# A change to a kernel

A Trainium2 kernel in raw Bass. Each change is traced through the code before it is run; then its result is given, and at the end why.

## The inputs

From the reference program:

~~~python
D_MODEL = 1024
BATCH = 1
SEQ = 256
DEPTH = 2
CTX_LEN = 256
GRID_W = 64
GLA_HEADS = 4
GLA_KEY = D_MODEL // 2
GLA_VAL = D_MODEL
GLA_DK = GLA_KEY // GLA_HEADS
GLA_DV = GLA_VAL // GLA_HEADS
GLA_GATE_RANK = 16
GLA_TAU = 16.0
GLA_CHUNK = 64
MLA_HEADS = D_MODEL // 128
MLA_Q_RANK = 3 * D_MODEL // 8
MLA_KV_RANK = D_MODEL // 4
MLA_NOPE = 128
MLA_ROPE = 64
MLA_V = 128
MLA_SCALE = (MLA_NOPE + MLA_ROPE) ** -0.5
ROPE_F = MLA_ROPE // 4
ROPE_BASE = 10000.0
Q_BLOCK = 128
CONV_CH = D_MODEL
CONV_WIDTH = 31
D_FF = 128 * ((8 * D_MODEL // 3 + 127) // 128)
FFN_CONV_WIDTH = 3
DN_ALPHA = (2.0 * DEPTH) ** 0.25
DN_BETA = (8.0 * DEPTH) ** -0.25
NORM_EPS = 1e-6
IN_SPLITS = (GLA_KEY, GLA_KEY, GLA_VAL, GLA_VAL, GLA_GATE_RANK, GLA_GATE_RANK,
             MLA_Q_RANK, MLA_KV_RANK, MLA_ROPE, 2 * CONV_CH, 3 * D_MODEL)
N_IN = sum(IN_SPLITS)
N_MIXERS = 4
HEAD_DIM = 64
N_HEADS = D_MODEL // HEAD_DIM
ROT_DIM = HEAD_DIM // 4
ROPE_THETA = 500000.0
N_HEADS_DIL = 8
def setup_inputs(seed=0):
    out = dict(first_inputs(seed))
    for name, value in second_inputs(seed + 1).items():
        if name != "x":
            out[name + "_2"] = value
    return out
def setup_inputs(seed=0):
    import zlib
    import numpy as np
    out = dict(_drawn_inputs(seed))
    spreads = {}
    factors = {'ctx': 7.696,
     'c_ctx': 4.781,
     'b_ada': 5.178,
     'b_in': 8.0,
     'gla_wa_f': 8.0,
     'gla_ba_f': 8.0,
     'gla_wa_b': 8.0,
     'gla_ba_b': 8.0,
     'gla_norm_g': 8.0,
     'mla_q_norm': 8.0,
     'mla_kv_norm': 8.0,
     'mla_wuq': 8.0,
     'mla_wukv': 3.214,
     'mla_wo': 2.933,
     'conv_db': 8.0,
     'conv_ln_g': 8.0,
     'conv_ln_b': 8.0,
     'ffn_db': 8.0,
     'g_ple_2': 7.563}
    for name, (base, spread) in spreads.items():
        noise = np.random.default_rng([zlib.crc32(name.encode()), seed]).standard_normal(out[name].shape)
        drawn = base * np.exp(spread * noise) if base else spread * noise
        out[name] = __import__('jax').numpy.asarray(drawn.astype(out[name].dtype))
    for name, factor in factors.items():
        out[name] = (out[name] * factor).astype(out[name].dtype)
    return out
~~~

## The kernel

This version passes the check below. Parts that the changes do not touch are left out, as marked.

~~~python
import math
from contextlib import ExitStack
import numpy as np
import concourse.bass as bass
from concourse import mybir
F32 = mybir.dt.float32
F32R = mybir.dt.float32r
U8 = mybir.dt.uint8
I32 = mybir.dt.int32
ALU = mybir.AluOpType
ACT = mybir.ActivationFunctionType
AX = mybir.AxisListType.X
# ... lines 13 to 36 left out
C_Q, C_K, C_V, C_R, C_GR, C_CQ, C_CKV, C_KR, C_CA, C_CG, C_BG = (
    0, 512, 1024, 2048, 3072, 3104, 3488, 3744, 3808, 4832, 5856)
def shape_constants():
    i = np.arange(P)
    cols, at = ([], []), {}
    def add(name, m, late=0):
        at[name] = (late, sum(c.shape[1] for c in cols[late]), m.shape[1])
# ... lines 44 to 67 left out
    masks = []
    for s in LEVELS:
        same = (i[:, None] // (2 * s)) == (i[None, :] // (2 * s))
        late = (i // s) % 2 == 1
        masks += [same & ~late[:, None] & late[None, :], same & late[:, None] & ~late[None, :]]
# ... lines 73 to 83 left out
    return (np.concatenate(cols[0], 1), np.concatenate(cols[1], 1),
            np.concatenate(masks, 1).astype(np.float32), at)
def vector_rows(a):
# ... lines 87 to 89 left out
    for l in range(2):
        b = a["b_in"][l]
        for name, c0, n in (("bq", C_Q, 512), ("bk", C_K, 512), ("br", C_R, 1024), ("bcq", C_CQ, 384),
# ... lines 93 to 107 left out
class Plan:
    def __init__(self):
# ... lines 110 to 115 left out
        self.units, self.unit_at, self.split_after = [], {}, {}
# ... lines 117 to 130 left out
    def tiles(self, name, n):
        self.reserve(name, n)
        for j in range(n):
            self.place(self.first[name] + j)
    def gemm(self, name, chunks, split=lambda i: False, after=lambda j: None, done=0, total=0):
        if not done:
            self.reserve(name, total or sum(ends for _, ends in chunks))
            self.chunk0[name] = len(self.chunk_at)
        t = self.first[name] + done
        for i, (loads, ends) in enumerate(chunks):
            c = len(self.loads)
            if split(i):
                for j in range(ends):
                    self.unit_at[t + j] = len(self.units)
                    self.units.append((t + j, c, j))
                self.split_after[c] = len(self.units)
            self.loads.append(loads)
            self.chunk_at.append(None)
            for j in range(ends):
                self.place(t)
                t += 1
                if j == ends - 1:
                    self.chunk_at[c] = self.signals["gemm"]
                after(j)
            if not ends:
                self.signals["gemm"] += 1
                self.chunk_at[c] = self.signals["gemm"]
# ... lines 158 to 182 left out
def build(nc, a, consts, late_consts, masks, const_at, out):
    W = a
    base = (nc.sbuf_base + 63) // 64 * 64
    limit = nc.sbuf_usable_end
    def new(name, shape, at, dt=F32):
        size = (int(np.prod(shape[1:])) * (1 if dt == U8 else 4) + 63) // 64 * 64
        assert at + size <= limit, (name, at + size - limit)
        return nc.alloc_sbuf_tensor_at(name, list(shape), dt, offset=at), at + size
# ... lines 191 to 198 left out
    for name, ap in rows:
        where[name] = r0
        n, did = ap.shape[0], 0
# ... lines 202 to 212 left out
    RAW, CN, MK, VEC, MOD, CT, SC, RSC, GR, ST, TA, td_at = area(
        at, ("wring", [P, RING, CHUNK]), ("consts", [P, consts.shape[1]]), ("level_masks", [P, masks.shape[1]], U8),
        ("vectors", [P, NG * P]), ("mod", [P, 2, 48, 2]), ("c_cols", [P, 2, KD]), ("silu_c", [P, KD, 2]), ("row_scale", [P, 4]),
        ("gate_rank", [P, 512]), ("stats", [P, 2, 4]), ("tmp_act", [P, 4, 512]))
    TD, t_at = area(td_at, ("tmp_dve", [P, 4, 512]))
# ... lines 218 to 251 left out
    MOL, MOH, _ = area(s_at, ("mla_out_lo", [P, KD, 512], F32R), ("mla_out_hi", [P, KD, 512], F32R))
    XD = nc.dram_tensor("x_kept", (P, KD * 512), F32).ap()
    def weight_slot(name, hi_at, lo_at):
        return [area(at, (f"{name}_{part}", [P, KD, P], F32R))[0][:, :, :]
                for part, at in (("hi", hi_at), ("lo", lo_at))]
    SLOTS = {0: (WH[:, 0, :, :], WL[:, 0, :, :]), 1: (WH[:, 1, :, :], WL[:, 1, :, :]),
             12: (WH1[:, 0, :, :], WL1[:, 0, :, :]), 13: (WH1[:, 1, :, :], WL1[:, 1, :, :])}
    for name, slot_no, hi_at, lo_at in (
            ("conv_gate_w0", 3, s_at + 34816, s_at + 38912), ("conv_gate_w1", 4, s_at + 43008, s_at + 47104),
            ("branch_w0", 6, base + 57344, base + 61440), ("branch_w1", 7, td_at + 4096, td_at - 8192),
            ("mix_out_w", 8, base + 49152, base + 53248), ("up_w0", 9, s_at + 24576, s_at + 28672),
            ("up_w1", 10, s_at + 32768, s_at + 36864), ("up_w2", 11, s_at + 40960, s_at + 45056)):
        SLOTS[slot_no] = weight_slot(name, hi_at, lo_at)
    OVERLAP = {0: (0, 6, 8), 1: (1, 6, 8)}
    QK, V2, C2, PTK, P2, CS, SN, _ = area(
        s_at, ("b2_qk", [P, 24, SEQ]), ("b2_v", [P, 2, 1536]), ("late_consts", [P, late_consts.shape[1]]),
        ("ple_t", [P, 2, SEQ]), ("ple_rows", [P, 2, SEQ]), ("b2_cos", [P, SEQ]), ("b2_sin", [P, SEQ]))
    HN, _ = area(s_at, ("ff_h", [P, 16, 512], F32R))
    Y, SQ2, _ = area(g_at, ("b2_y", [P, KD, SEQ]), ("b2_sq", [P, KD, SEQ]))
    PW, _ = area(b_at + KD * 1024, ("ple_add", [P, KD, SEQ]))
    B2, _ = area(b_at, ("b2_operand", [P, KD, SEQ]))
    ZS, _ = area(td_at - 8192, ("stick_z", [P, 2, 2, 384]))
    LF, _ = area(td_at, ("stick_failures", [P, 2, 2, 384]))
    XS, _ = area(t_at, ("stick_arg", [P, 2, 2, 384]))
    PD, _ = area(t_at, ("dil_probs", [P, 2, 768]))
    PDT, _ = area(g_at, ("dil_probs_t", [P, 2, 768]))
    NH, NL, _ = area(base + KD * 4096, ("narrow_hi", [P, 4, KD, P], F32R), ("narrow_lo", [P, 4, KD, P], F32R))
    AN, _ = area(base + KD * 2048, ("operand_narrow", [P, KD, 512], F32R))
    PS = nc.alloc_psum_tensor("banks", [P, BANKS, 512], F32)
    RS, RSP, EPSC = GR[:, 0:SEQ], GR[:, SEQ:512], RSC[:, 2:3]
    def hidden_lo(m):
        if m < 16:
            return LOB[:, m, :]
        return LOS[:, m - 16, :] if m < 19 else LOT[:, m - 19, :] if m < 21 else LOG[:, 0, :]
    def unit_slot(u):
        first, branch, mix_out, up, late = (pl.unit_at[pl.first[name]] for name in ("co0.0", "co0.1", "wout0", "up0", "co1.0"))
        for l, end in enumerate((first, late)):
            if key_units(l) <= u < end:
                return (0, 1, 12, 13)[(u - key_units(l)) % 4]
        if u >= late:
            v = u - late
            return 3 + v if v < 2 else 6 + v % 2 if v < 32 else 9 + v % 2
        if u < branch:
            return 3 + u - first
        if u < mix_out:
            return 6 + (u - branch) % 2
        if u < up:
# ... lines 299 to 304 stand in the diff
        t = pl.units[u][0]
        for l in range(2):
            v = pl.first[f"v{l}"]
            if v <= t < v + 8:
                return t + 1 - (t - v) % 2
        return t
    def unit_before(u):
        s = unit_slot(u)
        return max((v for v in range(u) if unit_slot(v) in OVERLAP.get(s, (s,))), default=None)
    def unit_parts(u):
        return SLOTS[unit_slot(u)]
    def conv_tile(m):
        return (m + 5) % KD
    def key_halves(l, m):
        return KH[:, m, :], KL[:, m, :]
    def query_halves(l, m):
        return KH[:, m, 0:toks(l)], KL[:, m, 0:toks(l)]
    def mix_halves(l, m):
        return (AN[:, m, SEQ:512], AN[:, m, 0:SEQ]) if l else (MXH[:, m, :], MXL[:, m, :])
    def conv_halves(l, m):
        return (COL[:, m, SEQ:512], COL[:, m, 0:SEQ]) if l else (COH[:, conv_tile(m), :], COL[:, m, :])
    def mla_halves(l, h):
        return (COH[:, h, SEQ:512], COH[:, h, 0:SEQ]) if l else (MOH[:, h, :], MOL[:, h, :])
    def out_halves(l, m):
        return (GLO[:, m, SEQ:512], GLO[:, m, 0:SEQ]) if l else (AH[:, m, :], GLO[:, m, :])
    def low_on_pool(v):
        first = pl.narrow_first["sqk"]
        return v >= first + 4 and v % 2 == 1
    def low_made(v):
        return (ev("narrow_lo_pool") if low_on_pool(v) else ev("narrow_lo"),
                sum(low_on_pool(i) == low_on_pool(v) for i in range(v + 1)))
    def cn(name, n0=0, n=None):
        late, c0, w = const_at[name]
        return (C2 if late else CN)[:, c0 + n0:c0 + (w if n is None else n0 + n)]
    def vec(name, m=0, n=1):
        return VEC[:, where[name] + m:where[name] + m + n]
    pl = Plan()
    def cols_chunk(w, c0, n=256):
        kt = w.shape[0] // P
        return [((0, kt, n), w.rearrange("(t p) n -> p t n", p=P)[:, :, c0:c0 + n])]
    def cols_phase(name, w, c0, n, split=True):
        ch = []
        for c in range(0, n, 256):
            k = min(256, n - c)
            ch.append((cols_chunk(w, c0 + c, k), k // P))
        pl.gemm(name, ch, lambda i: split)
    def value_phase(name, w, c0s, ends=2, split=True):
        pl.gemm(name, [(cols_chunk(w, c0), ends) for c0 in c0s], lambda i: split)
    def branch_phase(name, wo, win, c0, halves=range(KD)):
        for h in halves:
            pl.gemm(f"{name}.{h}", [(cols_chunk(wo if h % 2 else win, (0 if h % 2 else c0) + h // 2 * 256), 2)],
# ... lines 356 to 389 left out
    for l in range(2):
        win = W["w_in"][l]
        window[l] = [[] for _ in range(16 * len(sets[l]))]
        gap = 2 * len(sets[l])
        for m in range(KD):
            window[l][gap * m + 1 - l].append(("a", m))
            window[l][gap * m + 2 - l].insert(0, ("g", m))
        if l == 0:
            for n in range(3, 32, 6):
                window[0][n] = [("ada",), ("ada",)] + window[0][n]
                window[0][n + 3].append(("ada",))
    mixer_gemm, mixer_side = {0: (0, 1, 2), 1: (0, 1, 2, 3)}, (4, 5, 6, 7)
    def gla_tiles(l):
        pl.on("side", *mixer_side)
        for c0 in sets[l]:
            pl.tiles(f"ga{l}.{c0}.qk", 2)
            for i, (s, d) in enumerate(steps):
                pl.tiles(f"ga{l}.{c0}.{i}", 1 if s == P else 2)
            pl.tiles(f"go{l}.{c0}", 4)
            pl.tiles(f"gs{l}.{c0}", 2)
    def window_tiles(l):
        win = W["w_in"][l].rearrange("(t p) n -> p t n", p=P)
        for items in window[l]:
            for what, *of in items:
                pl.on("gemm", *mixer_gemm[l])
                if what == "ada":
                    ada_slot()
                elif what == "a":
                    m = of[0]
                    pl.gemm(f"conv{l}.{m}", [([(("pair", j), win[:, :, c + m * P:c + (m + 1) * P])
                                               for j, c in enumerate((C_CA, C_CG))], 2)])
    def mla_tiles(l):
        pl.on("side", *mixer_side)
        n_units = 16 * len(sets[l])
        def score_tiles(u):
            pl.on("side", *mixer_side[0:2])
            for j in range(2):
                pl.tiles(f"m{l}.s{u + j}", 1)
            pl.on("side", *mixer_side[2:4])
        score_tiles(0)
        for u in range(0, n_units, 2):
            for j in range(2):
                pl.tiles(f"m{l}.t{u + j}", 1)
            if u + 2 < n_units:
                score_tiles(u + 2)
            for j in range(2):
                pl.tiles(f"m{l}.v{u + j}", 1)
    for l in range(2):
# ... lines 438 to 450 stand in the diff
        pl.tiles(f"st{l}", 4)
        gla_tiles(l)
        window_tiles(l)
        pl.on("gemm", *mixer_gemm[l])
        for j in range(4):
            pl.gemm(f"r{l}.{j}", [(cols_chunk(win, C_R + 256 * j), 2)],
                    after=lambda j: None if l else ada_slot(j))
        branch_phase(f"wo{l}", W["gla_wo"][l], win, C_BG)
        cols_phase(f"cq{l}", win, C_CQ, 384, False)
        cols_phase(f"ckv{l}", win, C_CKV, 256, False)
        kr = win.rearrange("(t p) n -> p t n", p=P)[:, :, C_KR:C_KR + 64]
        pl.gemm(f"kr{l}", [([(("half", 0), kr), (("half", 1), kr)], 1)])
        pl.on("side", *mixer_side)
        pl.tiles(f"cs{l}", 2)
        pl.tiles(f"krr{l}", 1)
        pl.tiles(f"cln{l}", 2)
        pl.on("gemm", *mixer_gemm[l])
        branch_phase(f"co{l}", W["conv_wo"][l], win, C_BG + 2 * D, (0,))
        wuq = W["mla_wuq"][l].rearrange("(t p) (h c) -> p t h c", p=P, c=192)
        pl.gemm(f"uq{l}", [([(("uq", j), wuq[:, :, 2 * hp + j, 0:128]) for j in range(2)]
                            + [(("uqr", j), wuq[:, :, 2 * hp + j, 128:192]) for j in range(2)], 3)
                           for hp in range(4)])
        pl.on("side", *mixer_side)
        pl.tiles(f"qrr{l}", 4)
        mla_tiles(l)
        pl.on("gemm", *mixer_gemm[l])
        wukv = W["mla_wukv"][l].rearrange("(t p) (h c) -> p t h c", p=P, c=256)
        pl.gemm(f"ukv{l}", [([(("ukv", t), wukv[:, t, :, j * 128:(j + 1) * 128]) for t in range(2)], 8)
                            for j in range(2)])
        branch_phase(f"co{l}", W["conv_wo"][l], win, C_BG + 2 * D, range(1, KD))
        branch_phase(f"mo{l}", W["mla_wo"][l], win, C_BG + D, (0, 2, 4, 6, 1, 3, 5, 7))
        pl.on("gemm", *range(BANKS))
        cols_phase(f"wout{l}", W["w_out"][l], 0, D)
        pl.tiles(f"ln1_{l}", 2)
        ch = []
        for c in range(0, FF1, 256):
            ch += [(cols_chunk(W["ffn_wup"][l], c), 2), (cols_chunk(W["ffn_wup"][l], FF1 + c), 2)]
        if l == 0:
            pl.gemm("up0", ch, lambda i: True)
        else:
            pl.narrow_gemm("up1", [(loads, (1, 1)) for loads, _ in ch], "cols")
        view = W["ffn_wdown"][l].rearrange("(t p) n -> p t n", p=P)
        pl.narrow_gemm(f"down{l}", [([((0, 11, P), view[:, k:k + 11, m * P:(m + 1) * P])], (0, int(k > 0)))
                                    for m in range(KD) for k in (0, 11)], "cols")
        pl.tiles(f"ln2_{l}", 2)
    for l in range(2):
        pl.on("side", 7)
        pl.tiles(f"mpre{l}", 1)
        if l == 0:
            pl.on("gemm", *range(7))
            ws = W["w_in_sb_2"][0]
            pl.narrow_gemm("sqk", [(cols_chunk(ws, c), (1, 1)) for c in range(0, 2 * D, 256)], "cols")
            pl.narrow_gemm("sv", [(cols_chunk(ws, c), (0, 1)) for c in range(2 * D, 3 * D, 256)], "rows")
# ... lines 504 to 520 left out
            cols_phase("b2out0", W["w_out_sb_2"][0], 0, D, False)
        else:
            wd = W["w_in_dil_2"][0]
            pl.on("gemm", 0, 1, 2, 3)
            pl.narrow_gemm("dqk", [(cols_chunk(wd, g * 1536 + c), (1, 1)) for g in range(3)
# ... lines 526 to 531 left out
            pl.narrow_gemm("dv", [(cols_chunk(wd, g * 1536 + 1024 + c), (0, 1)) for g in range(3)
# ... lines 533 to 544 left out
            cols_phase("b2out1", W["w_out_dil_2"][0], 0, D, False)
# ... lines 546 to 549 left out
        for h in range(2):
            pl.on("gemm", 0, 1, 2, 3)
            pl.narrow_gemm(f"ffin{l}.{h}", [(cols_chunk(W["w_ff_in_2"][l], c), (1, 1))
# ... lines 553 to 563 left out
        pl.narrow_gemm(f"pg{l}", [(cols_chunk(W["w_ple_gate_2"][l], c), (1, 1)) for c in range(0, D, 256)], "cols")
    pl.tiles("xout", 4)
    pe_done = {"gemm": nc.alloc_semaphore("pe_done"), "side": nc.alloc_semaphore("side_done")}
# ... lines 567 to 569 left out
    def ev(name):
        if name not in events:
            events[name] = nc.alloc_semaphore(name)
        return events[name]
# ... lines 574 to 611 left out
    F, N = pl.first, pl.count
# ... lines 613 to 625 left out
        tiles = [("co", q) for q in range(2, 16)] + [("mo", m) for m in range(KD)]
# ... lines 627 to 637 left out
    def _(sp):
        for i, c in enumerate((a["c"][0], a["c_ctx"])):
            sp.dma_start(CT[:, i, :], c.rearrange("(t p) -> p t", p=P), allow_slow_non_contiguous=True).then_inc(ev("c_in"), 16)
        def small_loads(n):
# ... lines 642 to 646 left out
            if n == pl.chunk0["gr0"] + 1:
                sp.dma_start(TD.rearrange("p a n -> p (a n)")[:, 0:masks.shape[1]], masks).then_inc(ev("masks_in"), 16)
# ... lines 649 to 702 left out
    def _(pool):
# ... lines 704 to 708 left out
        for name, did, k, r in groups[0::2]:
            w = SRC[name].shape[1]
# ... lines 711 to 727 left out
    def _(pe):
# ... lines 729 to 733 left out
        def parts(t, n, ready, tokens=None):
            u = pl.unit_at[t]
# ... lines 736 to 750 left out
        def product3(t, l, halves, ready=None, n=None):
            u = pl.unit_at[t]
            pe.wait_ge(ev("w_lo"), u + 1)
            start_tile(t)
            wh, wl = unit_parts(u)
            out = bank(t, 0, n or toks(l))
            for k in range(KD):
                if ready:
                    ready(k)
                hi, lo = halves(l, k)
                pe.matmul(out, wh[:, k, :], hi, start=k == 0, stop=False)
                pe.matmul(out, wh[:, k, :], lo, start=False, stop=False)
                mm = pe.matmul(out, wl[:, k, :], hi, start=False, stop=k == KD - 1)
            mm.then_inc(*made(t))
        def value_rows(l):
            for c in range(4):
                t = F[f"v{l}"] + 2 * c
                u = pl.unit_at[t]
# ... lines 769 to 780 left out
        def branch_split(name, l, halves, event, chosen):
            for half in chosen:
                for j in range(2):
                    t = F[f"{name}{l}.{half}"] + j
                    if half % 2:
                        product3(t, l, halves,
                                 (lambda k: pe.wait_ge(ev(event), KD * l + k + 1)) if half == 1 and j == 0 else None)
                    else:
                        product3(t, l, mix_halves, (lambda k: pe.wait_ge(ev("mix_lo"), KD * l + k + 1))
# ... lines 790 to 797 left out
        def cols_a(name, n, skip=0):
            if F[name] not in pl.unit_at:
# ... lines 800 to 806 left out
        def first_tiles(n, ready, *names, idle=0):
# ... lines 808 to 810 left out
            for name, count in names:
                c = pl.chunk0[name]
                for i in range(count):
                    t = F[name] + i
                    if t in pl.unit_at:
                        u = pl.unit_at[t]
# ... lines 817 to 852 left out
        def rows_of(name, tokens):
            if F[name] in pl.unit_at:
# ... lines 855 to 1116 left out
                                           stop=jb == 1 and c0 > 0)
                        if c0 == 0:
                            for d in range(2):
                                mm = pe.matmul(o, SS[:, d, h, e * P:(e + 1) * P], E[:, d, h, :],
                                               start=False, stop=d == 1)
                    mm.then_inc(*made(t))
                for g in range(2):
                    t = F[f"gs{l}.{c0}"] + g
                    start_tile(t)
                    for h in range(2 * g, 2 * g + 2):
                        pe.wait_ge(*freed(F[f"go{l}.{c0}"] + h))
                        for e in range(2):
                            mm = pe.matmul(bank(t, (h % 2) * SEQ, (h % 2 + 1) * SEQ), cn("ones"),
                                           TA[:, h, e * SEQ:(e + 1) * SEQ], start=e == 0, stop=e == 1)
                    mm.then_inc(*made(t))
        def mla(l):
            n_units = 16 * len(sets[l])
            def scores(u):
                c0, qt = sets[l][u // 16], mla_unit(u)[1]
                nk = 512 - c0
                i = slice(c0 + qt * P, c0 + qt * P + P)
                for j in range(2):
                    t, h = F[f"m{l}.s{u + j}"], mla_unit(u + j)[0]
                    start_tile(t)
                    pe.matmul(bank(t, 0, nk), QN[:, h, i], KN[:, h, c0:512], start=True, stop=False)
                for j in range(2):
                    t, h = F[f"m{l}.s{u + j}"], mla_unit(u + j)[0]
                    r = slice(64 * j, 64 * j + 64)
                    mm = pe.matmul(bank(t, 0, nk), QR[h // 2][r, i], KR[r, c0:512], start=False, stop=True)
                mm.then_inc(made(t)[0], 2)
            scores(0)
            for u in range(0, n_units, 2):
                c0 = sets[l][u // 16]
                nk = 512 - c0
                for j in range(2):
                    counter("probs", 1)(0)
                    turn(F[f"m{l}.t{u + j}"], [PB[:, j, i * P:(i + 1) * P] for i in range(nk // P)])
                if u + 2 < n_units:
                    scores(u + 2)
                yield
                for j in range(2):
                    t, h = F[f"m{l}.v{u + j}"], mla_unit(u + j)[0]
                    pe.wait_ge(*freed(F[f"m{l}.t{u + j}"]))
                    start_tile(t)
                    for i in range(nk // P):
                        mm = pe.matmul(bank(t, 0, P), VM[:, c0 // P + i, h * P:(h + 1) * P],
                                       PT[:, j, i * P:(i + 1) * P], start=i == 0, stop=i == nk // P - 1)
                    mm.then_inc(*made(t))
# ... lines 1165 to 1170 stand in the diff
                t = F[f"z{l}"] + m
                start_tile(t)
# ... lines 1173 to 1179 stand in the diff
            value_rows(l)
            start_tile(F[f"kt{l}"])
            keep_clock(F[f"kt{l}"], 4)
            pe.wait_ge(ev("state_keys"), 2 * (l + 1))
            for d in range(2):
                for tok in range(2):
                    turn(F[f"kt{l}"] + 2 * d + tok, [E[:, d, h, tok * P:(tok + 1) * P] for h in range(4)])
            for i in range(8):
                pe.wait_ge(*freed(F[f"v{l}"] + i))
            for i in range(4):
                pe.wait_ge(*freed(F[f"kt{l}"] + i))
            for d in range(2):
                for hp in range(2):
                    t = F[f"st{l}"] + 2 * d + hp
                    start_tile(t)
                    for j in range(2):
                        for tok in range(2):
                            h = 2 * hp + j
                            mm = pe.matmul(bank(t, j * DV, (j + 1) * DV), KT[:, d, tok, h * P:(h + 1) * P],
                                           V[:, 2 + tok, h * DV:(h + 1) * DV], start=tok == 0, stop=tok == 1)
                    mm.then_inc(*made(t))
            for i in range(4):
                pe.wait_ge(*freed(F[f"k{l}"] + i))
                pe.wait_ge(*freed(F[f"q{l}"] + i))
            for n_step, _ in enumerate(gla(l)):
                for what, *of in window[l][n_step]:
                    if what == "ada":
                        ada_slot()
                    else:
                        m, half = of[0], what == "g"
                        t = F[f"conv{l}.{m}"] + half
                        arrived(pl.chunk0[f"conv{l}.{m}"])
                        start_tile(t)
                        w = part(pl.chunk0[f"conv{l}.{m}"], ("pair", half))
                        for k in range(KD):
                            mm = pe.matmul(bank(t, 0, n), w[:, k, :], AF[:, k, 0:n], start=k == 0, stop=k == KD - 1)
                        mm.then_inc(*made(t))
            for j in range(4):
                c, t = pl.chunk0[f"r{l}.{j}"], F[f"r{l}.{j}"]
                arrived(c)
                w = part(c, (0, KD, 256))
                for j in range(2):
                    start_tile(t + j)
                    for k in range(KD):
                        mm = pe.matmul(bank(t + j, 0, n), w[:, k, j * P:(j + 1) * P], AF[:, k, 0:n],
                                       start=k == 0, stop=k == KD - 1)
                    mm.then_inc(*made(t + j))
                    if l == 0:
# ... lines 1228 to 1297 left out
            for m in range(KD):
                product3(F[f"wout{l}"] + m, l, out_halves,
# ... lines 1300 to 1447 left out
    def _(act):
# ... lines 1449 to 1451 left out
        def own(dst, src, f, **kw):
            n_own[0] += 1
            act.activation(dst, src, f, **kw).then_inc(ev("act_chain"), 1)
            act.wait_ge(ev("act_chain"), n_own[0])
# ... lines 1456 to 1473 left out
        def product(t):
            if t in pl.unit_at:
                u = pl.unit_at[t]
# ... lines 1477 to 1505 left out
        def ahead(t):
            u, v = pl.unit_at[t], n_split[0]
# ... lines 1508 to 1576 left out
        for name, did, k, r in groups[1::2]:
            w = SRC[name].shape[1]
# ... lines 1579 to 1622 left out
        def gla(l):
            n_steps = 16 * len(sets[l])
            def rectangles(l, c0, i):
                s, d = STEPS[i]
                for b in range(2):
# ... lines 1628 to 1632 left out
                    for g in range(0, P, 2 * s):
                        queries, keys = (slice(g + h.start, g + h.stop) for h in halves(d, s))
                        ins = act.activation(AT[keys, b, :, b * P + queries.start:b * P + queries.stop],
                                             src[keys, :, queries], ACT.Copy)
# ... lines 1637 to 1645 left out
                c0, i = sets[l][n_step // 16], n_step % 16
                ga = F[f"ga{l}.{c0}.qk"]
                if n_step + 3 < n_steps:
                    decay(n_step + 3)
                if i == 0:
                    for b in range(2):
                        act.wait_ge(*done(ga + b))
                        op(AT[:, b, :, b * P:(b + 1) * P], bank(ga + b).rearrange("p (h i) -> p h i", h=4), ACT.Copy,
                           free(ga + b), scale=2.0)
                    if n_step:
                        deviation(l, sets[l][0])
                if 1 <= i <= 2:
                    t = F[f"ga{l}.{c0}.{i - 1}"]
                    act.wait_ge(*done(t))
                    op(AT[:, 0, :, P:2 * P] if i == 1 else AT[:, 1, :, 0:P],
                       bank(t).rearrange("p (h i) -> p h i", h=4), ACT.Copy, free(t))
                if 3 <= i <= 6:
                    rectangles(l, c0, i - 1)
                if i == 15 and c0 == 0:
                    for d, cum in enumerate((CF, CB)):
                        act.wait_ge(*done(pl.last(f"ga{l}.{c0}.{12 + d}")))
                        op(E[:, d, :, :], cum[:, :, 0:SEQ], ACT.Exp, (ev("end_exp"), 1), scale=1.0 / TAU)
                yield
                if i < 15:
                    continue
                for h in range(4):
                    t = F[f"go{l}.{c0}"] + h
                    act.wait_ge(*done(t))
                    if h == 0:
                        act.wait_ge(*freed(F[f"z{l}"] + 7))
                        if l == 0 and c0 == 0:
                            act.wait_ge(ev("gla_normed"), 2)
                    act.activation(B[:, 2 * h:2 * h + 2, c0:c0 + SEQ], bank(t).rearrange("p (e i) -> p e i", e=2),
                                   ACT.Copy)
                    op(TA[:, h, :], bank(t), ACT.Square, free(t))
        act.wait_ge(ev("mod_zeroed"), 1)
        for b in range(4):
            ada_rows(0, b)
        for l in range(2):
            n = toks(l)
            if l == 0:
                act.wait_ge(*done(pl.last("vec")))
            else:
                act.wait_ge(*done(pl.last("down0")))
            for m in range(KD):
                act.wait_ge(ev("operand_a"), KD * 2 * l + m + 1)
                op(KH[:, m, :], AF[:, m, :], ACT.Copy, (ev("keys_hi"), 1))
            split(n_split[0])
# ... lines 1694 to 1700 stand in the diff
                if m >= 2:
                    act.wait_ge(*freed(t - 2))
                ta = TA[:, m % 2, :]
                own(ta, bank(t), ACT.Abs, bias=vec(f"baf{l}" if m < 4 else f"bab{l}", m % 4))
                own(ta, ta, ACT.Exp, scale=-1.0)
                op(ta, ta, ACT.Ln, (ev("softplus"), 1), bias=1.0)
            while n_split[0] <= pl.unit_at[pl.last(f"v{l}")]:
                split(n_split[0])
            for d in range(2):
                act.wait_ge(ev("state_diff"), st_n[0] + 1)
                st_n[0] += 1
                op(E[:, d, :, :], E[:, d, :, :], ACT.Exp, (ev("state_exp"), 1), scale=1.0 / TAU)
            for i in range(4):
                t = F[f"kt{l}"] + i
                act.wait_ge(*done(t))
                op(KT[:, i // 2, i % 2, :], bank(t), ACT.Copy, free(t))
            act.wait_ge(*freed(pl.last(f"v{l}")))
            for i in range(4):
                t = F[f"st{l}"] + i
                act.wait_ge(*done(t))
                op(SS[:, i // 2, 2 * (i % 2):2 * (i % 2) + 2, :], bank(t).rearrange("p (h e) -> p h e", h=2),
                   ACT.Copy, free(t))
            for n_step, _ in enumerate(gla(l)):
                for what, *of in due(l, n_step):
                    gla_item(l, what, of)
            for what, *of in due_late(l):
                gla_item(l, what, of)
            deviation(l, 0)
            for m in range(KD):
                t = F[f"r{l}.{m // 2}"] + m % 2
                act.wait_ge(*done(t))
                if m == 0:
                    act.wait_ge(ev("gla_normed"), 2 * (3 if l else 2))
                if m >= 2:
                    act.wait_ge(*freed(F[f"r{l}.{m // 2 - 1}"] + m % 2))
                act.activation(TA[:, m % 2, 0:n], bank(t, 0, n), ACT.Sigmoid,
                               bias=vec(f"br{l}", m)).then_inc(ev("r_sig"), 1)
                if l == 0:
                    ada_slot(m % 2)
            wo = gates(f"wo{l}", l, 0, n)
            for q in range(2 * KD):
                if q % 4 < 2:
                    next(wo)
                if l == 0:
                    if q == 0:
                        act.wait_ge(ev("x_saved"), 16)
                    if q % 2:
# ... lines 1748 to 1859 left out
            up, up1 = pl.unit_at.get(F[f"up{l}"]), pl.narrow_first["up1"]
# ... lines 1861 to 2090 left out
    def _(dve):
        n_own = [0]
        def own(ins):
            n_own[0] += 1
            ins.then_inc(ev("dve_chain"), 1)
            dve.wait_ge(ev("dve_chain"), n_own[0])
# ... lines 2097 to 2155 left out
        def lows(u):
            while n_low[0] <= min(u, len(pl.units) - 1):
                v = n_low[0]
                n_low[0] += 1
                hi, lo = unit_parts(v)
                dve.wait_ge(ev("w_hi"), v + 1)
                tt(lo, unit(v)[1], hi.bitcast(F32), ALU.subtract).then_inc(ev("w_lo"), 1)
# ... lines 2163 to 2212 left out
            then(KD - 1)
        def rotate(t, x, cos, sin, event, k):
            dve.wait_ge(*done(t))
            tt(TD[:, k, 0:SEQ], bank(t, 0, SEQ), sin, ALU.mult).then_inc(*free(t))
            own(tt(x, x, cos, ALU.mult))
            dve.wait_ge(*freed(t))
            tt(x, x, TD[:, k, 0:SEQ], ALU.add).then_inc(ev(event), 1)
        def run(gen):
            for _ in gen:
                pass
        merged, n_root, n_dev = [0], [0], [0]
        for i in range(2):
            dve.wait_ge(ev("sigmoid_c"), i + 1)
            tt(SC[:, :, i], CT[:, i, :], TA[:, i, 0:KD], ALU.mult).then_inc(ev("silu_c"), 1)
        for i in range(KD):
            t = F["xin"] + i
            dve.wait_ge(*done(t))
            dve.tensor_copy(X[:, i, :], bank(t)).then_inc(*free(t))
        for i in range(N["vec"]):
            t = F["vec"] + i
            w = min(4, NG - 4 * i) * P
            dve.wait_ge(*done(t))
            dve.tensor_copy(VEC[:, i * 512:i * 512 + w], bank(t, 0, w)).then_inc(*free(t))
        for i in range(N["vec"]):
            dve.wait_ge(*freed(F["vec"] + i))
        def ada_mod(l, b):
            t = F[f"adat{l}.{b}"]
            dst = MOD[:, l, 4 * b:4 * b + 4, :]
            dve.wait_ge(*done(t))
            tt(dst, bank(t, 0, P).rearrange("p (m s) -> p m s", s=32)[:, :, 0:2],
               vec(f"ada{l}", 4 * b, 4).unsqueeze(2).broadcast_to([P, 4, 2]), ALU.add).then_inc(*free(t))
            dve.wait_ge(*freed(t))
            if b in (2, 3, 8, 9):
                own(ts(dst, dst, 1.0, None, ALU.add))
        ada_seen = [0]
        def ada_slot(spare=False):
            k = ada_seen[0]
            if not ada_due(k, spare):
                return
            ada_seen[0] += 1
            if k % 3 == 2:
                ada_mod(*ada_late[k // 3])
        for b in range(4):
            ada_mod(0, b)
        e_n, st_n, p_n = [0], [0], [0]
        for l in range(2):
            n = toks(l)
# ... lines 2260 to 2268 stand in the diff
            dve.wait_ge(*done(t))
            ts(GR[0:32, :], bank(t)[0:32, :], VEC[0:32, where[f"bgr{l}"]:where[f"bgr{l}"] + 1], None,
               ALU.add).then_inc(*free(t))
            def keys(m0, m1):
                for m in range(m0, m1):
# ... lines 2274 to 2283 stand in the diff
                dve.wait_ge(*done(t))
                dve.wait_ge(ev("softplus"), 8 * l + m + 1)
                own(ts(TD[:, 0, :], bank(t), b, 0.0, ALU.add, ALU.min))
                cum = (CF if m < 4 else CB)[:, m % 4, :]
                for s in range(2):
                    i = slice(s * SEQ, (s + 1) * SEQ)
                    ins = dve.tensor_tensor_scan(cum[:, i], TD[:, 0, i], TA[:, m % 2, i], 0.0, ALU.add, ALU.subtract)
                    if s == 1 and m < 4:
                        ins.then_inc(*free(t))
                    else:
                        own(ins)
                if m < 4:
                    dve.wait_ge(*freed(t))
                else:
                    own(tt(TD[:, 0, :], TD[:, 0, :], TA[:, m % 2, :], ALU.subtract))
                    own(dve.tensor_copy(TD[:, 1, 0:2], cum.rearrange("p (s n) -> p s n", n=SEQ)[:, :, SEQ - 1]))
                    own(tt(cum, TD[:, 0, :], cum, ALU.subtract))
# ... lines 2301 to 2310 stand in the diff
                ts(Q[:, m, 0:n], bank(t, 0, n), vec(f"bq{l}", m), DK ** -0.5, ALU.add, ALU.mult).then_inc(*free(t))
                lows(pl.unit_at[t] + 4)
            dve.wait_ge(ev("v_bias_in"), 16 * (l + 1))
            for i in range(8):
                t = F[f"v{l}"] + i
                c, tok = slice(i // 2 * 256, i // 2 * 256 + 256), slice(2 * (i % 2), 2 * (i % 2) + 2)
                dve.wait_ge(*done(t))
                tt(V[:, tok, c], bank(t).rearrange("p (k n) -> p k n", k=2),
                   BV[:, c].unsqueeze(1).broadcast_to([P, 2, 256]), ALU.add).then_inc(*free(t))
                if i % 2:
                    lows(min(pl.unit_at[t] + 4, pl.unit_at[pl.last(f"v{l}")]))
            for d, (cum, at_) in enumerate(((CF, 511), (CB, SEQ))):
                tt(E[:, d, :, :], cum[:, :, at_:at_ + 1].broadcast_to([P, 4, SEQ]), cum[:, :, SEQ:512],
                   ALU.subtract).then_inc(ev("state_diff"), 1)
            for d in range(2):
                st_n[0] += 1
                dve.wait_ge(ev("state_exp"), st_n[0])
                tt(E[:, d, :, :], E[:, d, :, :], K[:, :, SEQ:512], ALU.mult).then_inc(ev("state_keys"), 1)
            ns = len(segs(l))
            if l:
                dve.wait_ge(*done(pl.last("up0")))
            dve.memset(HP[:, :, 0:ns, 0:HALF], 0.0)
            dve.memset(HP[:, :, 0:ns, HALF + SEQ:], 0.0).then_inc(ev("conv_padded"), 1)
            def taps():
                for m in range(KD):
                    dst = CV[:, m, 0:n].rearrange("p (s n) -> p s n", n=SEQ)
                    for k in range(TAPS):
                        src = HP[:, m % HPS, 0:ns, k:k + SEQ]
                        w = vec(f"cdw{l}", k * KD + m)
                        if k == 0:
                            dve.wait_ge(*freed(F[f"conv{l}.{m}"]))
                            own(ts(dst, src, w, vec(f"cdb{l}", m), ALU.mult, ALU.add))
                        elif k < TAPS - 1:
                            own(stt(dst, src, w, dst, ALU.mult, ALU.add))
                        else:
                            stt(dst, src, w, dst, ALU.mult, ALU.add).then_inc(ev("conv_out"), 1)
                        yield
            todo, ready = taps(), [0]
            def fill(k):
                k = min(k, ready[0])
                ready[0] -= k
                for _ in range(k):
                    next(todo)
            def conv_in(m):
                t = F[f"conv{l}.{m}"]
                x = HP[:, m % HPS, 0:ns, HALF:HALF + SEQ]
                dve.wait_ge(*freed(t + 1))
                stt(x, bank(t, 0, n).rearrange("p (s n) -> p s n", n=SEQ), vec(f"bca{l}", m), x, ALU.add,
# ... lines 2359 to 2361 left out
            def diff(n_step):
# ... lines 2363 to 2369 left out
                queries, keys = halves(d, s)
                e = e_parts(n_step, s)
                tt(e[:, :, :, queries], cum[:, :, :, queries], mid, ALU.subtract)
                tt(e[:, :, :, keys], mid, cum[:, :, :, keys], ALU.subtract).then_inc(ev("level_diff"), 1)
# ... lines 2374 to 2381 left out
            def pick(c0, i):
# ... lines 2383 to 2385 left out
                for b in range(2):
# ... lines 2387 to 2390 left out
                    mask = MK[:, mi * P:(mi + 1) * P]
# ... lines 2392 to 2475 left out
            lows(n_low[0] + 1)
# ... lines 2477 to 2496 left out
            for m in range(KD):
# ... lines 2498 to 2500 left out
                if m == 5:
                    lows(n_low[0] + 1)
# ... lines 2503 to 2538 left out
            for u in range(0, n_units, 2):
                if u + 2 < n_units:
                    softmax(u + 2)
                for left, (name, q) in zip(range(len(fillers[u // 2]), 0, -1), fillers[u // 2]):
                    filler(name, q)
                    if left > 2:
                        lows(n_low[0])
                value(u)
                value(u + 1)
                lows(n_low[0] + min(len(fillers[u // 2]), 2) - 1)
# ... lines 2549 to 2559 left out
            for q in range(KD):
                next(mo)
                lows(n_low[0])
# ... lines 2563 to 2570 left out
            def up_weights(m):
                if l and m >= 5:
                    narrow(up1 + m - 5, 0)
                if 0 < m < KD - 1 or l == 0 and m:
                    lows(n_low[0] + m // 7)
            residual(f"wout{l}", n, SQB, up_weights)
            def trunk_low(m):
                low(l, m)
                if m == KD - 2:
                    if l:
                        narrow(up1 + 3, 0)
                    else:
                        lows(n_low[0])
# ... lines 2584 to 2628 left out
            else:
                down, up_last = pl.narrow_first["down0"], pl.unit_at[pl.last("up0")]
                for m in range(0, FT1, 2):
                    u = pl.unit_at[F["up0"] + 2 * m]
                    ffn_taps(m, 0)
                    lows(min(u + (2 if m else 3), up_last))
# ... lines 2635 to 2637 left out
                    lows(min(u + 3, up_last))
# ... lines 2639 to 2641 left out
                    lows(min(u + 4, up_last))
# ... lines 2643 to 2646 left out
                    lows(min(u + 5, up_last))
# ... lines 2648 to 2862 left out
def kernel(**inputs):
# ... lines 2864 to 2868 left out
    early, late, masks, const_at = shape_constants()
    arrays, aps = {}, {}
    for name in [*_INS, "early_consts", "late_consts", "level_masks"]:
        v = {"early_consts": early, "late_consts": late, "level_masks": masks}.get(name)
        v = _np.ascontiguousarray(inputs[name] if v is None else v)
        arrays[f"in_{name}_dram"] = v
        aps[name] = nc.dram_tensor(f"in_{name}_dram", v.shape, _mybir.dt.from_np(v.dtype), kind="ExternalInput").ap()
# ... lines 2876 to 2879 left out
~~~

## The check

Each version is built for the chip and then run in the instruction-level simulator with its race detector on. The run must end, and the outputs must be finite and agree with the reference within bounds. A version can fail by a data race, a semaphore race, a deadlock, NaN or inf, wrong values, a read of memory that it has not written, or a refusal by the build. The simulator fills memory that was never written with NaN and refuses most reads of bytes that still belong to an earlier tile.

## Change 1, to the kernel above

~~~diff
--- before.py
+++ after.py
@@ -299,6 +299,8 @@
             return 8 if (u - mix_out) % 2 == 0 else 6
         i = u - up
         return 9 + i if i < 3 else (i - 3) % 2
+    def z_splits(l):
+        return (4, 6) if l else (1, 3, 4, 5, 6, 7)
     def key_units(l):
         return pl.unit_at[pl.first[f"k{l}"] + 2 * l]
     def unit_last(u):
@@ -438,13 +440,9 @@
         win = W["w_in"][l]
         pl.on("gemm", *range(BANKS))
         cols_phase(f"gr{l}", win, C_GR, P, False)
-        if l == 0:
-            pl.tiles(f"z{l}", 8)
-            cols_phase(f"k{l}", win, C_K, 512)
-        else:
-            pl.gemm(f"k{l}", [(cols_chunk(win, C_K), 2)], total=4)
-            pl.tiles(f"z{l}", 8)
-            pl.gemm(f"k{l}", [(cols_chunk(win, C_K + 256), 2)], lambda i: True, done=2)
+        pl.gemm(f"k{l}", [(cols_chunk(win, C_K), 2)], lambda i: l == 0, total=4)
+        pl.tiles(f"z{l}", 8)
+        pl.gemm(f"k{l}", [(cols_chunk(win, C_K + 256), 2)], lambda i: True, done=2)
         cols_phase(f"q{l}", win, C_Q, 512)
         value_phase(f"v{l}", win, range(C_V, C_V + D, 256), 2)
         pl.tiles(f"kt{l}", 4)
@@ -1165,6 +1163,9 @@
         for l in range(2):
             n = toks(l)
             first_tiles(512, a_ready(), (f"gr{l}", 1), *([(f"k{l}", 2)] if l else []), idle=5 * l)
+            if l == 0:
+                for m in range(2):
+                    product3(F["k0"] + m, 0, key_halves, None if m else lambda k: pe.wait_ge(ev("keys_lo"), k + 1), 512)
             pe.wait_ge(*freed(F[f"gr{l}"]))
             pe.wait_ge(ev("gate_w_in"), 32 * (l + 1))
             for m in range(8):
@@ -1173,7 +1174,7 @@
                 pe.matmul(bank(t), WA[0:32, m * P:(m + 1) * P], GR[0:32, :],
                           start=True, stop=True).then_inc(*made(t))
             pe.wait_ge(ev("keys_lo"), KD * (l + 1))
-            for m in range(2 * l, 4):
+            for m in range(2, 4):
                 product3(F[f"k{l}"] + m, l, key_halves, n=512)
             for m in range(4):
                 product3(F[f"q{l}"] + m, l, query_halves)
@@ -1694,7 +1695,7 @@
             split(n_split[0])
             log_table()
             for m in range(8):
-                if m == 4 or m == 6:
+                if m in z_splits(l):
                     split(n_split[0])
                 t = F[f"z{l}"] + m
                 act.wait_ge(*done(t))
@@ -2260,9 +2261,9 @@
             assert l == 0 or ada_seen[0] == 3 * len(ada_late)
             if l == 0:
                 operand_a()
-                dve.wait_ge(ev("masks_in"), 16)
-                own(dve.tensor_copy(MK[:, :], TD.rearrange("p a n -> p (a n)")[:, 0:masks.shape[1]]))
             for m in range(KD):
+                if l == 0 and m in (2, 5):
+                    lows(m // 5)
                 dve.wait_ge(ev("keys_hi"), KD * l + m + 1)
                 tt(KL[:, m, :], AF[:, m, :], KH[:, m, :].bitcast(F32), ALU.subtract).then_inc(ev("keys_lo"), 1)
             t = F[f"gr{l}"]
@@ -2274,10 +2275,13 @@
                     t = F[f"k{l}"] + m
                     dve.wait_ge(*done(t))
                     ts(K[:, m, :], bank(t), vec(f"bk{l}", m), None, ALU.add).then_inc(*free(t))
-                    if t in pl.unit_at:
+                    if m >= 2:
                         lows(pl.unit_at[t] + 4)
+            if l == 0:
+                dve.wait_ge(ev("masks_in"), 16)
+                own(dve.tensor_copy(MK[:, :], TD.rearrange("p a n -> p (a n)")[:, 0:masks.shape[1]]))
             lows(key_units(l) + 1)
-            keys(0, 2 * l)
+            keys(0, 2)
             for m in range(8):
                 t = F[f"z{l}"] + m
                 b = vec(f"baf{l}" if m < 4 else f"bab{l}", m % 4)
@@ -2301,10 +2305,10 @@
                     own(ts(cum[:, 0:SEQ], cum[:, 0:SEQ], TD[:, 1, 0:1], None, ALU.add))
                     ts(cum[:, SEQ:512], cum[:, SEQ:512], TD[:, 1, 1:2], None, ALU.add).then_inc(*free(t))
                     dve.wait_ge(*freed(t))
-                if m == 4 or m == 6:
+                if m in z_splits(l):
                     lows(n_low[0])
             dve.wait_ge(*freed(F[f"z{l}"] + 7))
-            keys(2 * l, 4)
+            keys(2, 4)
             for m in range(4):
                 t = F[f"q{l}"] + m
                 dve.wait_ge(*done(t))
~~~

### Trace

1. Hunks in order.
 - `z_splits(l)`: new helper, (1,3,4,5,6,7) for l=0 and (4,6) for l=1.
 - Plan: k0 is now placed as 2 tiles, then z0 (8 tiles), then 2 more k0 tiles. It touches banks, `pe_done` counts, units and chunks.
 - PE: for l=0, two `product3` calls on k0.0 and k0.1 come before the wait on gr0. The later key loop becomes `range(2, 4)`.
 - ACT: `split` is called at `m in z_splits(l)`.
 - DVE: the copy TD to MK moves after the GR evacuation. `lows(m // 5)` enters the KL loop at m=2 and m=5.
 - DVE: `keys` calls `lows` when `m >= 2`. `keys(0, 2)` runs before z and `keys(2, 4)` after it.
 - DVE: `lows(n_low[0])` follows z tiles in `z_splits(l)`.

2. Plan arithmetic. The first `gemm` has `done=0`, so `reserve(name, 4)` and `chunk0` are set. The second has `done=2`, so `t = first + 2`, and `chunk0` stays. z has no loads, so the second k0 chunk is still chunk0+1 and the load order gr, k, k, q, q, v is unchanged. The lambda `lambda i: l == 0` is called inside `gemm` at once, so its late binding is harmless. For l=0 the k0 tiles get four consecutive units, as before. For l=1 the first chunk stays unsplit, as in the removed branch.

3. Slots. `key_units(0)` is `unit_at[first["k0"]]`. Call it unit 0: k0 is 0..3, q0 is 4..7, v0 starts at 8. Slots cycle 0,1,12,13. If `key_units(0)` were not 0, `lows(0)` and `lows(1)` would do less, but `lows(key_units(l) + 1)` would have to come before k0's low parts. DVE reaches that call without waiting on k0. With `key_units(0)` 0 no cycle arises here.

4. PE order against the placement. Placement: gr0, k0.0, k0.1, z0..z7, k0.2, k0.3, q0. PE issue: `first_tiles` gr0, two `product3`, eight z matmuls, `range(2, 4)`, then q. They agree, so the `done` counts match. DVE evacuates gr, k0.0, k0.1, z0..z7, k0.2, k0.3, q, also in placement order, so `freed` holds whether it counts per bank or per stream.

5. Banks, over eight in turn. With gr0 in b, k0.0 and k0.1 take b+1 and b+2, z0..z4 take b+3..b+7, z5 takes b, z6 takes b+1, z7 takes b+2, k0.2 takes z0's bank and k0.3 takes z1's. z6 needs k0.0 freed. DVE does that in `keys(0, 2)`, ahead of z, waiting only on `done` of k0.0, which PE issues before z. The eight z matmuls therefore depend on no z evacuation.

6. Can PE and DVE block each other at the front? PE k0.0 waits for `w_lo` >= 1, then `keys_lo` >= k+1. k0.1 waits for `w_lo` >= 2. DVE gives KL 0 and 1, then at m=2 `lows(0)` waits for `w_hi` >= 1. ACT reaches `split` 0 after eight `keys_hi` copies, which need `operand_a` up to 8. For l=0 `operand_a()` is called before the KL loop. ACT does not wait on `keys_lo`. At m=5 `lows(1)` needs `w_hi` >= 2, the second split directly behind the first. DVE goes on to m=7 and then GR, whose matmul was issued ahead of k0.0. No cycle.

7. Are k0.1's operands ordered, with `ready` None? PE is one stream and k0.0 has already waited for `keys_lo` 8 at k=7. Each `keys_lo` increment follows a wait on `keys_hi`, so KH is covered too. `n=512` makes the output 512 fp32, one bank. `start` is set at k=0 only.

8. ACT splits in z for l=0. Splits 0 and 1 come before; m=1 gives 2, m=3 gives 3, m=4 gives 4, m=5 gives 5, m=6 gives 6, m=7 gives 7. Split 4 reuses unit 0's slot and needs k0.0 finished; split 5 needs k0.1. Both are issued before any z matmul, which is what the reordering buys. Split 6 reuses slot 12 and needs k0.2, which PE issues after all z.
 Does that wait close on itself? k0.2 needs z0 freed, `keys_lo` 8 and `w_lo` >= 3. Unit 2's low is made by DVE after z1, with `w_hi` 3 from ACT before z1. ACT has finished z0..z5 when it stands at split 6, so DVE can reach that point. k0.2 completes.

9. Split 7 needs k0.3: z1's bank freed and `w_lo` >= 4, made after z3 from split 3. It is met before DVE needs z7's softplus. DVE after z4 makes low 4, after z5 low 5, after z6 low 6, after z7 low 7; each matching split stands before ACT's same z tile. `n_low` starts z at 2, since `lows(key_units(l) + 1)` finds 0 and 1 done. Counts agree on both sides at 8.

10. After z: `keys(2, 4)` calls `lows(6)` and `lows(7)`, no work. q0.0 (unit 4) calls `lows(8)`, needing split 8, which reuses slot 0 and needs q0.0 finished. DVE has already waited for q0.0 done. q0.0 has `w_lo` 5. The remaining pace matches the old one.

11. Ring. Split 7 needs chunk gr0+4. A chunk slot is released by split and low counts or by PE counts. Gr0 is consumed first, and k chunk 1 is released once units 0 and 1 are done, before z. RING and the SP loop are left out, so the exact depth cannot be formed. All releases happen earlier than before or at the same place.

12. Masks. SP loads them into TD. The copy used to precede the KL loop. Does anything write TD between the old place and the new one? KL writes KL, `lows` writes `lo` of slots 0 and 1, and the GR step writes GR. The first TD write is z's `ts(TD[:, 0, :], ...)`, after the copy. `own` waits for the copy to complete, which closes the DVE hazard. MK is first read in `pick`, in the gla steps.

13. `if m >= 2` against `t in pl.unit_at`: for l=0 tiles 0 and 1 no longer call `lows(4)` and `lows(5)`, which would have waited on splits ACT does only in z. For l=1, tiles 2 and 3 are exactly the split ones. For l=1 `keys(0, 2)` and `keys(2, 4)` equal the old `2 * l` forms.

14. Earlier writes: K tiles 0 and 1 before z, WL slots 0 and 1 during KL, and slots 12 and 13 at m=1 and 3 instead of 4 and 6. The declarations of K, WH1 and WL1 are left out, so aliasing with a startup buffer cannot be excluded. WH slots 0 and 1 were already written that early. For l=1 K tiles were already written before z.

15. Weighing. Every wait chain closes and no build rule is touched. The riskiest new access is ACT's split 6 over slot 12 in mid-z; it is closed by PE's k0.2, which needs `keys_lo` 8, `w_lo` 3 and z0 freed. The remaining doubt is unseen aliasing of the early writes. The forecast is a pass.

Verdict before the run: it passes the check (chance of passing: 82 in 100).

### Result

The version passed the check. It also gave the right result on a Trainium2 chip.

## Why change 1 passed

A near version deadlocked:

~~~text
DeadlockException: Deadlock detected!
simulate(): machine quiescent with 17 timeline(s) still parked — deadlock:
  Core 0: ACT waits for DVE, DVE waits for ACT.
  Core 0: ACT is stuck at I-18534 (Activation, kernel.py:1453): bank_free6 (Sem108) is 2 and must be >= 3. DVE I-23155 (TensorScalarPtr, kernel.py:2292) would add 1, but comes 8 instructions after I-23140, where DVE is stuck; 144 more instruct
~~~

From that version to this one:

~~~diff
--- before.py
+++ after.py
@@ -300,4 +300,6 @@
         i = u - up
         return 9 + i if i < 3 else (i - 3) % 2
+    def z_splits(l):
+        return (4, 6) if l else (1, 3, 4, 5, 6, 7)
     def key_units(l):
         return pl.unit_at[pl.first[f"k{l}"] + 2 * l]
@@ -1694,5 +1696,5 @@
             log_table()
             for m in range(8):
-                if m == 4 or m == 6:
+                if m in z_splits(l):
                     split(n_split[0])
                 t = F[f"z{l}"] + m
@@ -2274,5 +2276,5 @@
                     dve.wait_ge(*done(t))
                     ts(K[:, m, :], bank(t), vec(f"bk{l}", m), None, ALU.add).then_inc(*free(t))
-                    if t in pl.unit_at:
+                    if m >= 2:
                         lows(pl.unit_at[t] + 4)
             if l == 0:
@@ -2304,5 +2306,5 @@
                     ts(cum[:, SEQ:512], cum[:, SEQ:512], TD[:, 1, 1:2], None, ALU.add).then_inc(*free(t))
                     dve.wait_ge(*freed(t))
-                if m == 4 or m == 6:
+                if m in z_splits(l):
                     lows(n_low[0])
             dve.wait_ge(*freed(F[f"z{l}"] + 7))
~~~

The riskiest place is the key evacuation before the z tiles. `keys(0, 2)` now runs on DVE before z for l=0 too, and k0's tiles are split units. Under the old guard `if t in pl.unit_at`, k0.0 (unit 0) calls `lows(4)`. DVE then waits for `w_hi` >= 3, but before z ACT has made only two splits.

The near version shows this cycle. ACT's third split stood at m=4, while at m=2 ACT meets `act.wait_ge(*freed(t - 2))`, which needs z0's free. The message has ACT at an `Activation` waiting for `bank_free6`, whose increment lies 8 instructions beyond where DVE is stuck. The pair is likely z0's `tensor_tensor_scan(...)` with `free(t)`, behind the subtract of unit 2 in `lows`.

`if m >= 2` removes the calls for tiles 0 and 1, and is the line that prevents the cycle. `z_splits` alone would not be enough (not run): `lows(4)` needs `w_hi` 5, and split 3 at m=3 already stands behind z0's free. With both edits, ACT and DVE use the same list, and each split precedes the z tile after which its low part is made.

The rule comes from the code and the message: no in-order engine may wait for work its partner issues only after that engine's own later instruction.

The trace in hindsight. The forecast was right. Step 13 decided it: tiles 0 and 1 no longer call `lows(4)` and `lows(5)`, "which would have waited on splits ACT does only in z". Steps 8 and 9 closed the other half by pairing splits 2 to 7 with lows 2 to 7. Step 3 assumed k0's first unit is 0, step 5 that there are eight banks; step 11 (ring depth) and step 14 (aliasing of early writes) rested on left-out lines. The pass settles both doubts for the simulator; the chip run gave the right result but does not prove every ordering there.

To carry over. When an evacuation is moved ahead of a loop, list the waits hidden in its helper calls, and check that the partner engine issues each awaited increment before any instruction of its own that needs the work now placed behind that wait.
